# A change to a kernel

A Trainium2 kernel in raw Bass. Each change is traced through the code before it is run; then its result is given, and at the end why.

## The inputs

From the reference program:

~~~python
D_MODEL = 1024
BATCH = 1
SEQ = 512
DEPTH = 2
N_A_LAYERS = DEPTH // 2
N_B_LAYERS = DEPTH - N_A_LAYERS
GLA_HEADS = 4
GLA_DK = D_MODEL // 2 // GLA_HEADS
GLA_DV = D_MODEL // GLA_HEADS
GLA_GATE_RANK = 16
GLA_GATE_NORM = 16.0
GLA_CHUNK = 64
FOX_HEADS = 16
FOX_DH = D_MODEL // FOX_HEADS
FOX_BLOCK = 128
N_EXPERTS = 16
N_GROUPS = 4
EXPERTS_PER_GROUP = N_EXPERTS // N_GROUPS
TOP_K = 2
D_EXPERT = D_MODEL // 2
ALPHA = float((2 * DEPTH) ** 0.25)
BETA = float((8 * DEPTH) ** -0.25)
LN_EPS = 1e-5
RMS_EPS = 1e-6
kernel_name = "yoco_gla_fox_grouped_moe_deepnorm"
_drawn_inputs = setup_inputs
def setup_inputs(seed: int = 0) -> dict:
    key = jax.random.key(seed)
    ks = jax.random.split(key, 24)
    def nrm(k, shape, scale):
        return jax.random.normal(k, shape, jnp.float32) * scale
    HK = GLA_HEADS * GLA_DK
    HV = GLA_HEADS * GLA_DV
    FD = FOX_HEADS * FOX_DH
    s_in = D_MODEL ** -0.5
    x = nrm(ks[0], (BATCH, SEQ, D_MODEL), 1.0)
    gla_w_in = jnp.concatenate([
        nrm(ks[1], (N_A_LAYERS, D_MODEL, 2 * HK), s_in),
        nrm(ks[2], (N_A_LAYERS, D_MODEL, HV), s_in * BETA),
        nrm(ks[3], (N_A_LAYERS, D_MODEL, HV + GLA_GATE_RANK), s_in),
    ], axis=-1)
    gla_w_gk = nrm(ks[4], (N_A_LAYERS, GLA_GATE_RANK, HK), GLA_GATE_RANK ** -0.5)
    gla_b_gk = nrm(ks[5], (N_A_LAYERS, HK), 0.1)
    gla_norm_g = 1.0 + nrm(ks[6], (N_A_LAYERS, GLA_DV), 0.02)
    gla_w_out = nrm(ks[7], (N_A_LAYERS, HV, D_MODEL), (HV ** -0.5) * BETA)
    kv_w = jnp.concatenate([
        nrm(ks[8], (D_MODEL, FD), s_in),
        nrm(ks[9], (D_MODEL, FD), s_in * BETA),
        nrm(ks[10], (D_MODEL, FOX_HEADS), s_in),
    ], axis=-1)
    forget_bias = jax.random.uniform(ks[11], (FOX_HEADS,), jnp.float32, minval=1.0, maxval=4.0)
    fox_w_qg = nrm(ks[12], (N_B_LAYERS, D_MODEL, 2 * FD), s_in)
    fox_w_out = nrm(ks[13], (N_B_LAYERS, FD, D_MODEL), (FD ** -0.5) * BETA)
    router_w = nrm(ks[14], (D_MODEL, N_EXPERTS), s_in)
    router_bias = nrm(ks[15], (N_EXPERTS,), 0.01)
    moe_w_gate = nrm(ks[16], (DEPTH, N_EXPERTS, D_MODEL, D_EXPERT), s_in)
    moe_w_up = nrm(ks[17], (DEPTH, N_EXPERTS, D_MODEL, D_EXPERT), s_in)
    moe_w_down = nrm(ks[18], (DEPTH, N_EXPERTS, D_EXPERT, D_MODEL), (D_EXPERT ** -0.5) * BETA)
    ln_g = 1.0 + nrm(ks[19], (DEPTH, 2, D_MODEL), 0.02)
    ln_b = nrm(ks[20], (DEPTH, 2, D_MODEL), 0.02)
    return {"x": x, "gla_w_in": gla_w_in, "gla_w_gk": gla_w_gk, "gla_b_gk": gla_b_gk,
            "gla_norm_g": gla_norm_g, "gla_w_out": gla_w_out, "kv_w": kv_w,
            "forget_bias": forget_bias, "fox_w_qg": fox_w_qg, "fox_w_out": fox_w_out,
            "router_w": router_w, "router_bias": router_bias, "moe_w_gate": moe_w_gate,
            "moe_w_up": moe_w_up, "moe_w_down": moe_w_down, "ln_g": ln_g, "ln_b": ln_b}
def setup_inputs(seed=0):
    import zlib
    import numpy as np
    out = dict(_drawn_inputs(seed))
    spreads = {}
    factors = {'gla_norm_g': 2.938}
    for name, (base, spread) in spreads.items():
        noise = np.random.default_rng([zlib.crc32(name.encode()), seed]).standard_normal(out[name].shape)
        drawn = base * np.exp(spread * noise) if base else spread * noise
        out[name] = __import__('jax').numpy.asarray(drawn.astype(out[name].dtype))
    for name, factor in factors.items():
        out[name] = (out[name] * factor).astype(out[name].dtype)
    return out
~~~

## The kernel

This version passes the check below. Parts that the changes do not touch are left out, as marked.

~~~python
from contextlib import ExitStack
import concourse.bass as bass
from concourse import mybir
F32 = mybir.dt.float32
F32R = mybir.dt.float32r
BF16 = mybir.dt.bfloat16
I32 = mybir.dt.int32
U32 = mybir.dt.uint32
ALU = mybir.AluOpType
ACT = mybir.ActivationFunctionType
AX = mybir.AxisListType
P = 128
BANK = 512
class Steps:
    def __init__(self, sem):
        self.sem, self.n = sem, 0
    def mark(self, ins):
        self.n += 1
        ins.then_inc(self.sem, 1)
    def settle(self, eng):
        eng.wait_ge(self.sem, self.n)
def yoco_trunk(nc, x, gla_w_in, gla_w_gk, gla_b_gk, gla_norm_g, gla_w_out, kv_w, forget_bias, fox_w_qg,
               fox_w_out, router_w, router_bias, moe_w_gate, moe_w_up, moe_w_down, ln_g, ln_b, out):
    _, S, D = x.shape
    DEPTH, E, _, DE = moe_w_gate.shape
# ... lines 26 to 31 left out
    DH = fox_w_out.shape[1] // H_B
# ... lines 33 to 35 left out
    T = S // P
    TABLES = 6
    K = D // P
    KE = DE // P
# ... lines 40 to 42 left out
    BIG = float(4 * S)
# ... lines 44 to 50 left out
    CHUNKS = 4
    GLA_PIECES = 8
    FOX_PIECES = 10
    gla0, fox0 = 0, GLA_PIECES
# ... lines 55 to 62 left out
    HALF = K * BANK // 2
# ... lines 64 to 68 left out
    for e_ in range(E + 1):
        if e_ < E:
            turns += [("gate", e_), ("up", e_)]
        if e_ >= 1:
# ... lines 73 to 78 stand in the diff
        L, p = (0, n) if n < fox0 else (1, n - fox0)
        return L, p, 2 * p % PAIRED, (2 * p + 1) % PAIRED
    def released_for(n, high):
        L, p, lo_slot, hi_slot = mix_piece(n)
        if p >= (1 if high else 3):
            return before_mix[L] + p - (1 if high else 2)
        return 0
    ctx = ExitStack()
    with ctx:
        def sb(name, shape, dt=F32):
            return ctx.enter_context(nc.sbuf_tensor(name, shape, dt))
        def sem(name):
            return ctx.enter_context(nc.semaphore(name))
# ... lines 92 to 94 left out
        H = sb("resid", [P, T, D])
        hT_hi = sb("featT", [P, K, S], F32R)
        hT_lo = ring_r[:, RING - 1, :].rearrange("p (k n) -> p k n", k=K)
        arena_at = -(-nc.sbuf_base // 32) * 32
# ... lines 99 to 107 left out
        slot1 = sb("slot1", [P, P])
# ... lines 109 to 113 left out
        row_id = sb("row_id", [P, T])
# ... lines 115 to 132 left out
        ps = ctx.enter_context(nc.psum_tensor("ps", [P, 8, BANK], F32))
        def at(off, *dims):
            n = 1
            for d in dims:
                n *= d
            v = arena[:, off:off + n]
            if len(dims) == 2:
                v = v.rearrange("p (a b) -> p a b", a=dims[0])
            if len(dims) == 3:
                v = v.rearrange("p (a b c) -> p a b c", a=dims[0], b=dims[1])
            return v
# ... lines 144 to 159 left out
        cumT = at(6144, S)
        kq = at(10240, 3, 2, S)
        o_hi = nc.alloc_sbuf_tensor_at("o_hi", [P, 8, S], F32R, offset=arena_at + 4 * 10240)[:, :, :]
        v_b = at(14336, T, D)
        o_lo = nc.alloc_sbuf_tensor_at("o_lo", [P, T, D], F32R, offset=arena_at + 4 * 14336)[:, :, :]
        rmin = at(18432, 64)
        rsum = at(18496, 64)
        rinv = at(18560, 64)
        f_log, f_tmp = rmin, rinv
        xg = at(2048, 2, D)
        Hp = at(2048, T, D)
# ... lines 171 to 176 stand in the diff
        spare = hT_hi[:, :, :].rearrange("p k s -> p (k s)")
        onehot = spare[:, 0:2 * BANK].rearrange("p (a n) -> p a n", a=2)
        coneh = spare[:, 2 * BANK:3 * BANK]
        info = spare[:, 3 * BANK:3 * BANK + T * E * 4].rearrange("p (t e c) -> p t e c", t=T, c=4)
        rt = [at(14656 + 64 * n, T, E) for n in range(12)]
        rs = [at(14656 + 64 * 12 + 16 * n, T, GROUPS) for n in range(8)]
        rv = [at(14656 + 64 * 14 + 4 * n, T) for n in range(8)]
        total = at(14656 + 64 * 14 + 32, E)[0:1, :]
# ... lines 185 to 188 left out
        w_free = sem("w_free")
        w_high, w_low = sem("w_high"), sem("w_low")
# ... lines 191 to 195 left out
        proj_done = sem("proj_done")
        ev_act, ev_dve = sem("ev_act"), sem("ev_dve")
# ... lines 198 to 216 left out
        hot, tbl_done, tbl_ev = sem("hot"), sem("tbl_done"), sem("tbl_ev")
        gathered = [sem("gathered0"), sem("gathered1")]
        scattered = [sem("scattered0"), sem("scattered1")]
        xt_done, xt_ev = sem("xt_done"), sem("xt_ev")
        silu_done, hid_done, y_ev = sem("silu_done"), sem("hid_done"), sem("y_ev")
        ht_done, ht_high, ht_ev, xt_high = (sem(n) for n in ("ht_done", "ht_high", "ht_ev", "xt_high"))
        c_copy, c_rank, c_hot, c_tbl, c_idx, c_gat, c_xt, c_xe = (
            sem("cold_" + n) for n in ("copy", "rank", "hot", "tbl", "idx", "gathered", "xt", "xt_ev"))
# ... lines 225 to 230 stand in the diff
        cum_put = [sem("cum_put0"), sem("cum_put1")]
        sc_done, sc_masked, sc_min, p_done, p_norm, pt_done, pt_ev, pv_done, pv_ev = (
# ... lines 233 to 257 left out
        U_FOX = len(units)
# ... lines 259 to 261 left out
        U_PAIRS = len(units)
        PIECE_K, PIECE_Q, PIECE_G = (fox0 + 2, fox0 + 5), (fox0 + 3, fox0 + 6), (fox0 + 4, fox0 + 7)
# ... lines 264 to 271 left out
        for p, t in OUT_ORDER:
            plan("ob", fox0 + 8 + p, (p, t), "dve")
# ... lines 274 to 279 stand in the diff
            return held[-1] if held else None
        def ends_piece(u):
            return all(x_[1] != units[u][1] for x_ in units[u + 1:])
        halves_of = [(u, h) for u in range(U_PAIRS + 2, U_OUT) for h in range(2)]
# ... lines 284 to 299 left out
        def taken(u):
            e = units[u][3]
            return (ev_act if e == "act" else ev_dve), sum(1 for x_ in units[:u + 1] if x_[3] == e)
# ... lines 303 to 307 left out
        TP_X, TP_MIX, TP_RT, TP_L0 = 0, [1], [2, 4], 3
        def turn_bank(turn, t, kk):
            return (2 * t) % 6 + kk if turn == TP_X else kk
        def split_chunk(n, q):
            _, _, lo_slot, hi_slot = mix_piece(n)
            c = slice(q * (K * BANK // CHUNKS), (q + 1) * (K * BANK // CHUNKS))
            return ring[:, lo_slot, c], ring_r[:, hi_slot, c], ring_r[:, lo_slot, c]
# ... lines 315 to 320 left out
        def half_views(L, n):
            slot, c = half_slot(L, n)
            turn = (n % HIGH_HALVES) // 2
            high = high_arena[:, n % 2, :] if turn == 0 else ring_r[:, (4, 5)[turn - 1], c]
# ... lines 325 to 327 left out
        def _(sp):
            for t in range(T):
                sp.dma_start(H[:, t, :], x[0, t * P:(t + 1) * P, :]).then_inc(x_loaded[t], 16)
            def load(slot, src):
                dst = ring[:, slot, :].rearrange("p (k n) -> p k n", k=src.shape[1])
                sp.dma_start(dst, src).then_inc(w_loaded[slot], 16)
            def cols(w, c):
                return w[:, c * BANK:(c + 1) * BANK].rearrange("(k p) n -> p k n", p=P)
            def straight(n0, srcs):
                for m, src in enumerate(srcs):
# ... lines 338 to 355 stand in the diff
                for n in range(HALVES):
                    kind, e = turns[n // 2]
                    h = n % 2
                    if n < 2:
                        sp.wait_ge(w_free, before_moe[L] - 2)
                    elif n < RAW_HALVES:
                        sp.wait_ge(w_free, before_moe[L])
                    else:
                        sp.wait_ge(half_used, half_count(L, n - RAW_HALVES))
# ... lines 365 to 377 left out
            for t in range(T):
                sp.wait_ge(ln_ready, 3 * T + t + 1)
                sp.dma_start(out[0][t * P:(t + 1) * P, :], H[:, t, :]).then_inc(stored, 16)
            sp.wait_ge(stored, 16 * T)
        @block.gpsimd
        def _(pool):
            own = Steps(pool_step)
            last_row = pool.to_reg(S - 1)
            n_const = [0]
            def const(ins):
                n_const[0] += 1
                ins.then_inc(consts, 1)
            def settle():
                pool.wait_ge(consts, n_const[0])
# ... lines 392 to 422 left out
            def inverse_deviation(N, t):
                pool.wait_ge(ln_stats, N * T + t + 1)
                pool.tensor_tensor(ln_r[:, t, 1:2], ln_r[:, t, 0:1], half[:, 0:1], ALU.pow).then_inc(ln_rstd, 1)
            def shift(t):
                pool.wait_ge(lnp_loaded, 64 * DEPTH)
                pool.wait_ge(ln_scaled, t + 1)
                pool.tensor_tensor(H[:, t, :], H[:, t, :], ln_p[:, 1, :], ALU.add).then_inc(ln_ready, 1)
            def layer_norm_rows(N):
                for s in range(T + 1):
                    if s < T:
                        inverse_deviation(N, s)
                    if s >= 1:
                        pool.wait_ge(ln_ready, N * T + s)
# ... lines 436 to 441 left out
            def gather(dst, rows, done):
                pool.sem_inc(moves, 1)
                pool.indirect_dma_start(out=dst, out_offset=None, in_=h_rows,
                                        in_offset=bass.IndirectOffsetOnAxis(ap=rows, axis=0),
                                        bounds_check=last_row, oob_is_err=False).then_inc(done, 16)
            def scatter(src, rows, done):
                pool.sem_inc(moves, 1)
                pool.indirect_dma_start(out=sum_rows, out_offset=bass.IndirectOffsetOnAxis(ap=rows, axis=0),
                                        in_=src, in_offset=None, bounds_check=last_row, oob_is_err=False,
                                        compute_op=ALU.add).then_inc(done, 16)
            def experts(L):
# ... lines 453 to 460 left out
                for e in range(3):
                    pool.wait_ge(tbl_ev, 2 * (E * L + e + 1))
                    if e == 2:
# ... lines 464 to 475 stand in the diff
                        pool.wait_ge(xt_done, 2 * (E * L + e + 2))
                        gather(xg[:, (e + 3) % 2, :], tokv[:, (e + 3) % TABLES, 0:1], gathered[(e + 3) % 2])
                pool.wait_ge(counted, L + 1)
# ... lines 479 to 485 stand in the diff
                            before = pool.value_load(parts[0:1, bass.ds(e, 1)], min_val=0, max_val=6 * E + 1)
                            with pool.Fori(0, 3) as m:
# ... lines 488 to 500 left out
                with pool.Else():
                    pool.nop()
# ... lines 503 to 508 stand in the diff
                if L == DEPTH - 1:
                    shift(T - 1)
# ... lines 511 to 534 left out
        def _(pe):
# ... lines 536 to 545 left out
            def products(o, left, right, k, n_k=K):
                pe.matmul(o, left[0], right[0], start=k == 0, stop=False)
                pe.matmul(o, left[0], right[1], start=False, stop=False)
                return pe.matmul(o, left[1], right[0], start=False, stop=k == n_k - 1)
            def hT_block(k, cols):
                return hT_hi[:, k, cols], hT_lo[:, k, cols]
            def unit(u, frees=0, ks=range(K)):
                kind, piece, blk, _ = units[u]
                if ks[0] == 0 and bank_before(u) is not None:
                    pe.wait_ge(*taken(bank_before(u)))
# ... lines 556 to 560 left out
                for k in ks:
                    if first and k % (K // CHUNKS) == 0:
                        pe.wait_ge(w_low, CHUNKS * piece + k // (K // CHUNKS) + 1)
                    if kind in ("qa", "ka", "qb", "kb", "gb"):
                        f = slice(blk % 4 * P, (blk % 4 + 1) * P)
                        mm = products(o, (w_hi[:, k, f], w_lo[:, k, f]), hT_block(k, slice(0, S)), k)
                    elif kind == "ob":
# ... lines 568 to 571 left out
                        mm = products(o, left, (w_hi[:, k, :], w_lo[:, k, :]), k)
                    else:
                        t = blk[1]
                        mm = products(o, hT_block(k, slice(t * P, (t + 1) * P)), (w_hi[:, k, :], w_lo[:, k, :]), k)
# ... lines 576 to 581 stand in the diff
                          ).then_inc(w_free, frees)
            def narrow(t, w):
                n = 2 * w.shape[3]
                for k in range(K):
                    for m, part in enumerate(hT_block(k, slice(t * P, (t + 1) * P))):
# ... lines 587 to 626 left out
            def experts(L):
# ... lines 628 to 637 left out
                def turn_rows(src, done):
                    for kk in range(2):
# ... lines 640 to 642 left out
                        mm.then_inc(done, 1)
                def hidden_of(e):
                    return xgT[:, 0, :, 0:BANK] if e == E - 1 else hidT
# ... lines 646 to 649 left out
                def wide(o, left, kind, e):
                    for h in range(2):
                        n = half_of(kind, e, h)
                        pe.wait_ge(half_low, half_count(L, n))
                        _, high, low = (v.rearrange("p (k f) -> p k f", k=K // 2) for v in half_views(L, n))
                        for m in range(K // 2):
                            k = h * (K // 2) + m
                            rows = slice(k * P, (k + 1) * P)
                            mm = products(o, (left[:, 0, rows], left[:, 1, rows]), (high[:, m, :], low[:, m, :]), k)
                        mm.then_inc(half_used, 1)
                def down(e):
                    for h in range(2):
                        n = half_of("down", e, h)
                        pe.wait_ge(half_low, half_count(L, n))
                        _, high, low = (v.rearrange("p (k f) -> p k f", k=KE // 2) for v in half_views(L, n))
                        for m in range(KE // 2):
                            k = h * (KE // 2) + m
# ... lines 667 to 673 stand in the diff
                pe.wait_ge(rt_ready, L + 1)
                for e in range(3):
                    pe.wait_ge(hot, E * L + e + 1)
                    if e:
                        pe.wait_ge(tbl_ev, 2 * (E * L + e))
                    table(e, onehot[:, e % 2, :]).then_inc(tbl_done, 1)
                pe.wait_ge(gathered[0], 16 * (8 * L + 1))
                turn_rows(xg[:, 0, :], xt_done)
                for e in range(E + 1):
# ... lines 683 to 692 left out
                    if e == E - 1:
                        pe.wait_ge(ht_ev, E * L + e)
                        pe.wait_ge(hid_done, E * L + e + 1)
# ... lines 696 to 702 stand in the diff
                        pe.wait_ge(hid_done, E * L + e + 1)
                        turn_hidden(hid).then_inc(ht_done, 1)
                    if e + 3 < E:
                        pe.wait_ge(hot, E * L + e + 4)
                        pe.wait_ge(tbl_ev, 2 * (E * L + e + 3))
                        table(e + 3, onehot[:, (e + 3) % 2, :]).then_inc(tbl_done, 1)
                pe.wait_ge(counted, L + 1)
# ... lines 710 to 715 stand in the diff
                            before = pe.value_load(parts[0:1, bass.ds(e, 1)], min_val=0, max_val=6 * E + 1)
                            w_gate, w_up, w_down = (
                                ring[:, slot, :].rearrange("p (k n) -> p k n", k=k)
                                for slot, k in zip(COLD_SLOTS, (K, K, KE)))
                            with pe.Fori(0, 3) as m:
# ... lines 721 to 739 left out
                                for b in range(2):
                                    for k in range(KE):
                                        mm = pe.matmul(ps[:, 4 + b, :], chidT[:, k * P:(k + 1) * P],
                                                       w_down[:, k, b * BANK:(b + 1) * BANK],
# ... lines 744 to 750 left out
                        pe.nop()
                    pe.nop()
# ... lines 753 to 758 stand in the diff
                transpose_tile(TP_X, t, H)
            pe.wait_ge(par_low, 1)
            pe.wait_ge(tp_dve, 2 * T)
            for k in range(K):
                mm = products(ps[0:RANK, 6, :], (gkf[:, k, 0, :], gkf[:, k, 1, :]), hT_block(k, slice(0, S)), k)
# ... lines 764 to 784 left out
            for s in (ev_act, ev_dve):
                pe.wait_ge(s, sum(1 for x_ in units[:U_GLA_TAIL] if x_[3] == ("act" if s is ev_act else "dve")))
            decay_sums(0)
            for h in range(H_A):
# ... lines 789 to 815 left out
                for t in range(T):
# ... lines 817 to 820 left out
                    mm = pe.matmul(bank, att[:, t, :], mix[:, t, h * DV:(h + 1) * DV], start=True, stop=False,
                                   skip_group_check=True)
# ... lines 823 to 853 left out
            def scores(s):
# ... lines 855 to 858 left out
                for a in range(2):
                    if s:
                        pe.wait_ge(sc_min, 2 * (s - 1) + a + 1)
                    rows = slice(a * DH, (a + 1) * DH)
# ... lines 863 to 874 left out
            def values(p):
# ... lines 876 to 880 left out
                for n in range(T):
                    for a in range(2):
                        c = p * P + a * DH
                        mm = pe.matmul(ps[a * DH:(a + 1) * DH, VALUE, n * P:S], v_b[:, n, c:c + DH],
                                       prob_t[:, a, n, n * P:S], start=n == 0, stop=n == T - 1,
                                       skip_group_check=True)
# ... lines 887 to 907 left out
        def _(act):
            own = Steps(act_step)
# ... lines 910 to 930 left out
            def split(n, chunks=range(CHUNKS)):
                L, p, lo_slot, _ = mix_piece(n)
                for q in chunks:
                    if q == 0:
                        act.wait_ge(w_loaded[lo_slot], 16 * landed[n])
                        if released_for(n, True):
                            act.wait_ge(w_free, released_for(n, True))
                    w, high, _ = split_chunk(n, q)
                    act.copy(high, w).then_inc(w_high, 1)
            def take_tile(turn, t):
                for kk in range(2):
                    act.wait_ge(tp_done, 8 * turn + 2 * t + kk + 1)
                    act.copy(hT_hi[:, 4 * kk:4 * kk + 4, t * P:(t + 1) * P],
                             ps[:, turn_bank(turn, t, kk), :].rearrange("p (k n) -> p k n", k=4)).then_inc(tp_act, 1)
            def take(u):
# ... lines 946 to 950 left out
                if kind == "qa":
                    ins = act.copy(q_a[:, blk, :], src)
                elif kind == "va":
                    ins = act.copy(mix[:, blk[1], blk[0] * BANK:(blk[0] + 1) * BANK], src)
                elif kind == "vb":
                    ins = act.copy(v_b[:, blk[1], blk[0] * BANK:(blk[0] + 1) * BANK], src)
                elif kind == "qb":
                    if blk >= 3:
                        act.wait_ge(sc_done, 8 * (blk - 2))
                    ins = act.mul(kq[:, blk % 3, 1, :], src, -float(DH) ** -0.5)
                elif kind == "gb":
                    if blk >= 2:
                        act.wait_ge(o_gated, blk - 1)
                    ins = act.activation(gate_b[:, blk % 2, :], src, ACT.Tanh, scale=0.5)
# ... lines 965 to 998 left out
            def high_half(L, n):
# ... lines 1000 to 1006 left out
                w, high, _ = half_views(L, n)
                act.copy(high, w).then_inc(half_high, 1)
            def experts(L):
# ... lines 1010 to 1012 left out
                def take_rows(e):
                    for kk in range(2):
                        act.wait_ge(xt_done, 2 * (E * L + e) + kk + 1)
                        act.copy(xgT[:, e % 2, 0, kk * BANK:(kk + 1) * BANK], ps[:, kk, :]).then_inc(xt_high, 1)
# ... lines 1017 to 1020 left out
                for t in range(T):
                    act.wait_ge(h_scaled, T * L + t + 1)
                    act.dma_start(sum_rows[t * P:(t + 1) * P, :], H[:, t, :]).then_inc(sums_begun, 16)
                take_rows(0)
                def take_hidden(e):
                    act.wait_ge(ht_done, E * L + e + 1)
                    dst = xgT[:, 0, 0, 0:BANK] if e == E - 1 else hidT[:, 0, :]
                    act.copy(dst, ps[:, 6, :]).then_inc(ht_high, 1)
                for e in range(E + 1):
# ... lines 1030 to 1045 left out
                        take_hidden(e)
                        high_half(L, half_of("down", e, 1))
# ... lines 1048 to 1056 stand in the diff
                most = act.value_load(counts[0:1, E:E + 1], min_val=0, max_val=S)
                with act.If(most > P):
                    with act.Fori(0, E) as e:
                        n_rows = act.value_load(counts[0:1, bass.ds(e, 1)], min_val=0, max_val=S)
                        with act.If(n_rows > P):
# ... lines 1062 to 1066 left out
                            with act.Fori(0, 3) as m:
                                c = before + m
                                for kk in range(2):
                                    act.wait_ge(c_xt, c * 2 + kk + 1)
                                    act.copy(cxgT[:, kk * BANK:(kk + 1) * BANK], ps[:, kk, :]).then_inc(c_xe, 1)
# ... lines 1072 to 1076 left out
                                act.copy(cyb[:, 0:BANK], ps[:, 4, :]).then_inc(c_ya, 1)
# ... lines 1078 to 1085 left out
                if L == DEPTH - 1:
                    for t in range(T):
                        act.wait_ge(ln_centred, t + 1)
                        act.wait_ge(ln_rstd, (2 * L + 1) * T + t + 1)
                        act.mul(H[:, t, :], H[:, t, :], ln_r[:, t, 1:2]).then_inc(ln_scaled, 1)
# ... lines 1091 to 1121 left out
            def exps(h):
                b = h % 2
                for m in range(2):
# ... lines 1125 to 1129 left out
                    for dst, part, sign in ((e_bc, 0, 1.0), (k_inv, 0, -1.0), (k_end, 1, 1.0)):
                        act.activation(dst[:, b, cols].rearrange("p (t n) -> p t n", t=2), src[:, :, part, :],
                                       ACT.Exp, scale=sign).then_inc(bc_exp, 1)
            exps(0)
            for h in range(H_A):
                if h + 1 < H_A:
                    exps(h + 1)
                split(gla0 + 5, range(h, h + 1))
# ... lines 1138 to 1142 left out
                                   accum_out=ssq[:, t * H_A + h:t * H_A + h + 1]).then_inc(sq_done, 1)
            tail(0)
# ... lines 1145 to 1153 stand in the diff
            own.mark(act.activation(f_tmp, f_tmp, ACT.Exp, scale=-1.0))
            own.settle(act)
            act.activation(f_tmp, f_tmp, ACT.Ln, bias=1.0).then_inc(fl_ln, 1)
            for p in range(2):
                for t in range(T):
                    take(U_FOX + T * p + t)
                if p == 1:
                    act.wait_ge(cum_done, 1)
                    act.copy(cumT[0:H_B, :], ps[0:H_B, VALUE, :]).then_inc(cum_ev, 1)
                split(fox0 + 2 + p)
            def part_high(p):
# ... lines 1165 to 1167 left out
                act.copy(pair_high(p).rearrange("p (t n) -> p t n", t=T), pair_tokens(v_b, p)).then_inc(o_high, 1)
# ... lines 1169 to 1209 left out
        def _(dve):
            own = Steps(dve_step)
# ... lines 1212 to 1219 left out
            def split(n, chunks=range(CHUNKS)):
                for q in chunks:
                    dve.wait_ge(w_high, CHUNKS * n + q + 1)
                    w, high, low = split_chunk(n, q)
                    dve.tensor_tensor(low, w, high.bitcast(F32), ALU.subtract).then_inc(w_low, 1)
            def low_half(L, n):
                dve.wait_ge(half_high, half_count(L, n))
                w, high, low = half_views(L, n)
                dve.tensor_tensor(low, w, high.bitcast(F32), ALU.subtract).then_inc(half_low, 1)
            def take_tile(turn, t):
                for kk in range(2):
                    dve.wait_ge(tp_act, 2 * (4 * turn + t) + kk + 1)
                    block = slice(4 * kk, 4 * kk + 4), slice(t * P, (t + 1) * P)
                    dve.tensor_tensor(hT_lo[:, block[0], block[1]],
                                      ps[:, turn_bank(turn, t, kk), :].rearrange("p (k n) -> p k n", k=4),
                                      hT_hi[:, block[0], block[1]].bitcast(F32), ALU.subtract).then_inc(tp_dve, 1)
            def take(u):
# ... lines 1237 to 1241 left out
                if kind == "ka":
                    ins = dve.tensor_copy(k_a[:, blk, :], src)
                elif kind == "va":
                    ins = dve.tensor_copy(mix[:, blk[1], blk[0] * BANK:(blk[0] + 1) * BANK], src)
                elif kind == "vb":
                    ins = dve.tensor_copy(v_b[:, blk[1], blk[0] * BANK:(blk[0] + 1) * BANK], src)
                elif kind == "kb":
                    if blk >= 3:
                        dve.wait_ge(sc_done, 8 * (blk - 2))
                    ins = dve.tensor_copy(kq[:, blk % 3, 0, :], src)
                ins.then_inc(ev_dve, 1)
            def statistics(N, t):
                for p in range(2):
                    own.mark(dve.bn_stats(ln_bn[:, t, p, :], H[:, t, p * BANK:(p + 1) * BANK]))
                own.settle(dve)
                do(dve.bn_aggr(ln_mv[:, t, :], ln_bn[:, t, :, :].rearrange("p a b -> p (a b)")))
                dve.tensor_scalar(ln_r[:, t, 0:1], ln_mv[:, t, 1:2], LN_EPS, None, ALU.add).then_inc(ln_stats, 1)
            def centre(N, t):
                dve.wait_ge(lnp_loaded, 32 * (N + 1))
                ins = dve.scalar_tensor_tensor(out=H[:, t, :], in0=H[:, t, :], scalar=ln_mv[:, t, 0:1],
                                               in1=ln_p[:, 0, :], op0=ALU.subtract, op1=ALU.mult)
                if N == 2 * DEPTH - 1:
                    ins.then_inc(ln_centred, 1)
                else:
                    do(ins)
            def scale(N, t):
                dve.wait_ge(ln_rstd, N * T + t + 1)
                if N % 2:
                    dst, src, shift = H[:, t, :], H[:, t, :], ln_p[:, 1, :]
                else:
                    dst, src, shift = (blocks(Hp[:, t, :], K), dealt(H[:, t, :], K),
                                       dealt(ln_p[:, 1, :], K))
                dve.scalar_tensor_tensor(out=dst, in0=src, scalar=ln_r[:, t, 1:2], in1=shift,
                                         op0=ALU.mult, op1=ALU.add).then_inc(ln_ready, 1)
            def tail(L):
# ... lines 1277 to 1292 left out
                def add(t):
                    for p in range(2):
                        u = u0 + 8 + 2 * t + p
                        dve.wait_ge(proj_done, u + 1)
                        hp = H[:, t, p * BANK:(p + 1) * BANK]
# ... lines 1298 to 1391 left out
            def experts(L):
# ... lines 1393 to 1398 left out
                def take_rows(e):
                    for kk in range(2):
                        c = slice(kk * BANK, (kk + 1) * BANK)
                        dve.wait_ge(xt_high, 2 * (E * L + e) + kk + 1)
                        dve.tensor_tensor(xgT[:, e % 2, 1, c], ps[:, kk, :], xgT[:, e % 2, 0, c].bitcast(F32),
                                          ALU.subtract).then_inc(xt_ev, 1)
# ... lines 1405 to 1416 left out
                for e in range(E + 1):
# ... lines 1418 to 1428 left out
                    if e < E:
                        dve.wait_ge(silu_done, E * L + e + 1)
                        dve.wait_ge(half_used, half_count(L, half_of("up", e, 1)))
                        dve.wait_ge(tbl_ev, 2 * (E * L + e + 1))
                        dve.wait_ge(ht_done, E * L + e)
                        dve.scalar_tensor_tensor(out=blocks(hid, KE), in0=dealt(silu, KE),
                                                 scalar=tokg[:, e % TABLES:e % TABLES + 1],
                                                 in1=dealt(ps[:, 3, :], KE),
                                                 op0=ALU.mult, op1=ALU.mult).then_inc(hid_done, 1)
# ... lines 1438 to 1444 left out
                    if e < E:
                        dve.wait_ge(ht_high, E * L + e + 1)
                        pair = xgT[:, 0, :, 0:BANK] if e == E - 1 else hidT
                        dve.tensor_tensor(pair[:, 1, :], ps[:, 6, :], pair[:, 0, :].bitcast(F32),
                                          ALU.subtract).then_inc(ht_ev, 1)
                    if e == E - 1:
                        low_half(L, half_of("down", e, 1))
# ... lines 1452 to 1460 stand in the diff
                with dve.If(most > P):
                    with dve.Fori(0, E) as e:
                        n_rows = dve.value_load(counts[0:1, bass.ds(e, 1)], min_val=0, max_val=S)
                        with dve.If(n_rows > P):
# ... lines 1465 to 1467 left out
                            with dve.Fori(0, 3) as m:
# ... lines 1469 to 1471 left out
                                dve.tensor_scalar(cold_rank[:, :], cold_rank[:, :], -float(P), None,
                                                  ALU.add).then_inc(c_rank, 1)
# ... lines 1474 to 1478 left out
                                dve.tensor_scalar(coneh[:, s * P:(s + 1) * P], slot1[:, :],
                                                  cold_rank[:, s:s + 1], None, ALU.is_equal).then_inc(c_hot, 1)
# ... lines 1481 to 1485 left out
                                dve.scalar_tensor_tensor(out=blocks(chid, KE), in0=dealt(csilu, KE),
                                                         scalar=cold_gate[:, 0:1], in1=dealt(ps[:, 3, :], KE),
                                                         op0=ALU.mult, op1=ALU.mult).then_inc(c_hid, 1)
# ... lines 1489 to 1491 left out
                                dve.tensor_copy(cyb[:, BANK:2 * BANK], ps[:, 5, :]).then_inc(c_yd, 1)
# ... lines 1493 to 1495 left out
                        dve.nop()
                    dve.nop()
# ... lines 1498 to 1516 stand in the diff
            dve.memset(gr_in, 1.0).then_inc(gr_ev, 1)
            z_t = states.rearrange("p a b -> p (a b)").rearrange("p (t n) -> p t n", t=T)
# ... lines 1519 to 1521 left out
            take_tile(TP_X, 0)
            take_tile(TP_X, 1)
            split_narrow(0)
            take_tile(TP_X, 2)
            take_tile(TP_X, 3)
# ... lines 1527 to 1541 left out
            for t in range(T):
                dve.wait_ge(z_ln, t + 1)
                dve.tensor_tensor(gk[:, t, :], gk[:, t, :], z_t[:, t, :], ALU.subtract).then_inc(gk_ready, 1)
# ... lines 1545 to 1549 left out
            def decay(h):
                b = h % 2
                dve.wait_ge(bc_exp, 6 * (h + 1))
                dve.scalar_tensor_tensor(out=q_a[:, h, :], in0=q_a[:, h, :], scalar=float(DK) ** -0.5,
                                         in1=e_bc[:, b, :], op0=ALU.mult, op1=ALU.mult).then_inc(decayed, 1)
                for v in (k_inv, k_end):
                    dve.tensor_tensor(v[:, b, :], v[:, b, :], k_a[:, h, :], ALU.mult).then_inc(decayed, 1)
            dve.wait_ge(*taken(H_A - 1))
            dve.wait_ge(*taken(2 * H_A - 1))
# ... lines 1559 to 1667 left out
            for s in range(T + 1):
                for m in ((0, 1, 2), (3, 4), (5, 6), (7,), ())[s]:
# ... lines 1670 to 1672 left out
                    hp = H[:, t, p * BANK:(p + 1) * BANK]
# ... lines 1674 to 1686 left out
def one_hots4(dve, e, dst, done, ranks, slot1):
    T = ranks.shape[1]
    for s in range(T):
        ins = dve.tensor_scalar(dst[:, s * P:(s + 1) * P], slot1[:, :], ranks[:, s, e:e + 1], None, ALU.is_equal)
# ... lines 1691 to 1711 left out
~~~

## The check

Each version is built for the chip and then run in the instruction-level simulator with its race detector on. The run must end, and the outputs must be finite and agree with the reference within bounds. A version can fail by a data race, a semaphore race, a deadlock, NaN or inf, wrong values, a read of memory that it has not written, or a refusal by the build. The simulator fills memory that was never written with NaN and refuses most reads of bytes that still belong to an earlier tile. The race detector takes semaphore waits and drains, with what follows from them, as order. Queue order serves between TensorE's matmuls and transposes, except in the row-tile case below; on another engine it does not order a compute instruction's write after an earlier compute instruction's read, whatever the distance. It also counts as data races, when nothing orders them, two engines on one PSUM bank and 32-partition quadrant, reads included; two matmuls from different row tiles of one tiling mode into one bank and quadrant; and two Pool instructions in which different Q7 cores both read or both write the same 16 partitions, the cores being counted from each operand's start partition. A wait on an engine's compute instruction covers its earlier compute instructions. Most reads of SBUF or PSUM bytes last written under another tensor's name are refused, padding included.

## Change 1, to the kernel above

~~~diff
--- before.py
+++ after.py
@@ -73,6 +73,8 @@
             turns.append(("down", e_ - 1))
     def half_of(kind, e, h):
         return 2 * turns.index((kind, e)) + h
+    def result_bank(e):
+        return 2 if e == E - 1 else 4
     def half_count(L, n):
         return L * HALVES + n + 1
     def mix_piece(n):
@@ -171,6 +173,11 @@
         hid, silu = at(4096, BANK), at(4608, BANK)
         hidT, high_arena, xgT = hidT_r[:, :, :], high_r[:, :, :], xgT_r[:, :, :, :]
         yb = at(15744, 2, D)
+        y_hi = nc.alloc_sbuf_tensor_at("y_hi", [P, 2, D], F32R, offset=arena_at + 4 * 15744)[:, :, :]
+        y_lo = nc.alloc_sbuf_tensor_at("y_lo", [P, 2, D], F32R, offset=arena_at + 4 * 8192)[:, :, :]
+        tokf, tokc, tile_base = at(18200, 2), at(18208, 2, T), at(18224, T)
+        SCATTERED = E - 2
+        SUM_BANKS = ((0, 1), (6, 7), (4, 5), (2, 3))
         cxg, chid, csilu, chidT = at(2048, D), at(4096, BANK), at(4608, BANK), at(5120, BANK)
         cxgT, cyb = at(6144, D), at(7168, D)
         dummy = at(18000, P)
@@ -225,6 +232,7 @@
         c_gu, c_silu, c_hid, c_ht, c_he, c_y, c_ya, c_yd, c_sca = (
             sem("cold_" + n) for n in ("gate_up", "silu", "hid", "ht", "ht_ev", "y", "y_act", "y_dve", "scattered"))
         h_scaled, sums_begun = sem("h_scaled"), sem("sums_begun")
+        y_low, sum_hot, summed = sem("y_low"), sem("sum_hot"), sem("summed")
         sums_loaded = [sem(f"sums_loaded{n}") for n in range(T)]
         fl_done, fl_z, fl_ln, f_ready, cum_done, cum_ev, cum_stored = (
             sem(n) for n in ("fl_done", "fl_z", "fl_ln", "f_ready", "cum_done", "cum_ev", "cum_stored"))
@@ -274,6 +282,8 @@
         def unit_of(kind, blk):
             return next(u for u, x_ in enumerate(units) if x_[0] == kind and x_[2] == blk)
         def bank_of(u):
+            if U_FOX <= u < U_PAIRS:
+                return (7, 4, 5, 2, 3, 4, 5, 2)[u - U_FOX]
             return (u - U_PAIRS) % 2 if U_PAIRS <= u < U_OUT else 2 + u % 4
         def bank_before(u):
             held = [v for v in range(u) if bank_of(v) == bank_of(u)]
@@ -338,18 +348,18 @@
                     n = n0 + m
                     if n == 1:
                         sp.wait_ge(par_loaded, 16 * 7)
+                    if n == fox0:
+                        load_sums(0)
                     if n in (fox0, fox0 + 1):
                         held = [m for m in range(HALVES) if half_slot(0, m)[0] == mix_piece(n)[2]]
                         sp.wait_ge(half_used, half_count(0, held[-1]))
-                    if n == fox0 + 2:
-                        load_sums(0)
                     if released_for(n, False):
                         sp.wait_ge(w_free, released_for(n, False))
                     load(mix_piece(n)[2], src)
             def load_sums(L):
                 sp.wait_ge(cold_end, L + 1)
                 for done in scattered:
-                    sp.wait_ge(done, 16 * 8 * (L + 1))
+                    sp.wait_ge(done, 16 * (SCATTERED // 2) * (L + 1))
                 for t in range(T):
                     sp.dma_start(H[:, t, :], sum_rows[t * P:(t + 1) * P, :]).then_inc(sums_loaded[t], 16)
             def experts(L):
@@ -464,12 +474,12 @@
                         pool.wait_ge(xt_done, 2 * (E * L + 1))
                     gather(xg[:, e % 2, :], tokv[:, e, 0:1], gathered[e % 2])
                 for e in range(E + 1):
-                    if e >= 1:
+                    if 1 <= e <= SCATTERED:
                         pool.wait_ge(y_ev, 2 * (E * L + e))
                         if e == 1:
                             pool.wait_ge(sums_begun, 16 * T * (L + 1))
                         else:
-                            pool.wait_ge(scattered[e % 2], 16 * (8 * L + (e - 2) // 2 + 1))
+                            pool.wait_ge(scattered[e % 2], 16 * (SCATTERED // 2 * L + (e - 2) // 2 + 1))
                         scatter(yb[:, (e - 1) % 2, :], tokv[:, (e - 1) % TABLES, 1:2], scattered[(e - 1) % 2])
                     if e + 3 < E:
                         pool.wait_ge(tbl_ev, 2 * (E * L + e + 4))
@@ -479,7 +489,7 @@
                 most = pool.value_load(counts[0:1, E:E + 1], min_val=0, max_val=S)
                 with pool.If(most > P):
                     for n in range(2):
-                        pool.wait_ge(scattered[n], 16 * 8 * (L + 1))
+                        pool.wait_ge(scattered[n], 16 * (SCATTERED // 2) * (L + 1))
                     with pool.Fori(0, E) as e:
                         n = pool.value_load(counts[0:1, bass.ds(e, 1)], min_val=0, max_val=S)
                         with pool.If(n > P):
@@ -503,6 +513,11 @@
                 pool.nop()
                 pool.sem_inc(cold_end, 1)
                 for t in range(T):
+                    if L == 0 and t < 2:
+                        for q in (2 * t, 2 * t + 1):
+                            pool.wait_ge(w_high, CHUNKS * fox0 + q + 1)
+                            w, high, low = split_chunk(fox0, q)
+                            pool.tensor_tensor(low, w, high.bitcast(F32), ALU.subtract).then_inc(w_low, 1)
                     inverse_deviation(2 * L + 1, t)
                     if L == DEPTH - 1 and t:
                         shift(t - 1)
@@ -576,6 +591,8 @@
                 if ks[-1] == K - 1:
                     mm.then_inc(proj_done, 1)
                     if frees:
+                        if u == U_FOX + T - 1:
+                            pe.wait_ge(*taken(U_FOX))
                         marker(frees)
             def marker(frees):
                 pe.matmul(ps[:, 7, BANK - 2:BANK], ident[:, :], ident[:, 0:2], start=True, stop=True
@@ -667,7 +684,7 @@
                             rows = slice(k * P, (k + 1) * P)
                             for b in range(2):
                                 c = slice(b * BANK, (b + 1) * BANK)
-                                mm = products(ps[:, 4 + b, :], (hidden_of(e)[:, 0, rows], hidden_of(e)[:, 1, rows]),
+                                mm = products(ps[:, result_bank(e) + b, :], (hidden_of(e)[:, 0, rows], hidden_of(e)[:, 1, rows]),
                                               (high[:, m, c], low[:, m, c]), k, KE)
                         mm.then_inc(half_used, 1)
                 pe.wait_ge(rt_info, 2 * (L + 1))
@@ -696,7 +713,7 @@
                         turn_hidden(hid).then_inc(ht_done, 1)
                     if e >= 1:
                         pe.wait_ge(ht_ev, E * L + e)
-                        if e >= 2:
+                        if 2 <= e < E:
                             pe.wait_ge(y_ev, 2 * (E * L + e - 1))
                         down(e - 1)
                     if e < E - 1:
@@ -710,6 +727,7 @@
                 most = pe.value_load(counts[0:1, E:E + 1], min_val=0, max_val=S)
                 with pe.If(most > P):
                     pe.wait_ge(y_ev, 2 * E * (L + 1))
+                    pe.wait_ge(y_low, 4 * (L + 1))
                     with pe.Fori(0, E) as e:
                         n_rows = pe.value_load(counts[0:1, bass.ds(e, 1)], min_val=0, max_val=S)
                         with pe.If(n_rows > P):
@@ -753,6 +771,23 @@
                 with pe.Else():
                     pe.nop()
                 pe.nop()
+                def gather_sum(t, a):
+                    for b in range(2):
+                        for v in (y_hi, y_lo):
+                            mm = pe.matmul(ps[:, SUM_BANKS[t][b], :], onehot[:, a, t * P:(t + 1) * P],
+                                           v[:, a, b * BANK:(b + 1) * BANK], start=a == 0 and v is y_hi,
+                                           stop=a == 1 and v is y_lo, skip_group_check=True)
+                    return mm
+                pe.wait_ge(sum_hot, 2 * (L + 1))
+                pe.wait_ge(tbl_ev, 2 * E * (L + 1))
+                pe.wait_ge(y_low, 4 * L + 2)
+                for t in range(T - 1):
+                    gather_sum(t, 0)
+                pe.wait_ge(y_low, 4 * (L + 1))
+                for t in range(T - 1):
+                    gather_sum(t, 1).then_inc(summed, 1)
+                gather_sum(T - 1, 0)
+                gather_sum(T - 1, 1).then_inc(summed, 1)
             pe.wait_ge(consts, 17)
             for t in range(T):
                 pe.wait_ge(x_loaded[t], 16)
@@ -1048,9 +1083,11 @@
                     if e >= 1:
                         act.wait_ge(half_used, half_count(L, half_of("down", e - 1, 1)))
                         if e >= 3:
-                            act.wait_ge(scattered[(e - 1) % 2], 16 * (8 * L + (e - 1) // 2))
+                            act.wait_ge(scattered[(e - 1) % 2], 16 * (SCATTERED // 2 * L + (e - 1) // 2))
+                        dst = y_hi if e > SCATTERED else yb
                         for b in range(2):
-                            act.copy(yb[:, (e - 1) % 2, b * BANK:(b + 1) * BANK], ps[:, 4 + b, :]).then_inc(y_ev, 1)
+                            act.copy(dst[:, (e - 1) % 2, b * BANK:(b + 1) * BANK], ps[:, result_bank(e - 1) + b, :]
+                                     ).then_inc(y_ev, 1)
                     if e < E - 1:
                         take_hidden(e)
                 act.wait_ge(counted, L + 1)
@@ -1145,9 +1182,10 @@
             router(0)
             experts(0)
             split(fox0)
-            split(fox0 + 1)
             for t in range(T):
                 take_tile(TP_L0, t)
+                if t == 2:
+                    split(fox0 + 1)
             act.wait_ge(fl_z, 1)
             own.mark(act.activation(f_tmp, f_tmp, ACT.Abs))
             own.settle(act)
@@ -1452,9 +1490,29 @@
                     if e + 3 < E:
                         dve.wait_ge(tbl_done, E * L + e + 4)
                         if e >= 3:
-                            dve.wait_ge(scattered[(e - 3) % 2], 16 * (8 * L + (e - 3) // 2 + 1))
-                        m = (e + 3) % TABLES
+                            dve.wait_ge(scattered[(e - 3) % 2], 16 * (SCATTERED // 2 * L + (e - 3) // 2 + 1))
+                        m, a = (e + 3) % TABLES, (e + 3) % 2
+                        if e + 3 >= SCATTERED:
+                            own.mark(dve.tensor_scalar(tokf[:, a:a + 1], ps[:, 7, 0:1], BIG + 1.0, None, ALU.add))
+                            own.mark(dve.tensor_scalar(tile_base, row_id[:, :], row_id[:, 0:1], -1.0,
+                                                       ALU.subtract, ALU.mult))
                         take_table(tokv[:, m, :], tokg[:, m:m + 1], tbl_ev)
+                        if e + 3 >= SCATTERED:
+                            own.settle(dve)
+                            own.mark(dve.tensor_scalar(tokc[:, a, :], tile_base, tokf[:, a:a + 1], None, ALU.add))
+                    if e == E - 1:
+                        own.settle(dve)
+                        for a in range(2):
+                            for t in range(T):
+                                ins = dve.tensor_scalar(onehot[:, a, t * P:(t + 1) * P], slot1[:, :],
+                                                        tokc[:, a, t:t + 1], None, ALU.is_equal)
+                            ins.then_inc(sum_hot, 1)
+                    if e > SCATTERED:
+                        for b in range(2):
+                            c = slice(b * BANK, (b + 1) * BANK)
+                            dve.wait_ge(y_ev, 2 * (E * L + e - 1) + b + 1)
+                            dve.tensor_tensor(y_lo[:, (e - 1) % 2, c], ps[:, result_bank(e - 1) + b, :],
+                                              y_hi[:, (e - 1) % 2, c].bitcast(F32), ALU.subtract).then_inc(y_low, 1)
                     if e == 3:
                         count_parts(L)
                 most = dve.value_load(counts[0:1, E:E + 1], min_val=0, max_val=S)
@@ -1498,19 +1556,28 @@
                 with dve.Else():
                     dve.nop()
                 dve.nop()
-                if L == 0:
-                    split(fox0)
-                    split(fox0 + 1)
                 N = 2 * L + 1
-                for s in range(T + 1):
-                    if s < T:
-                        dve.wait_ge(sums_loaded[s], 16 * (L + 1))
-                        statistics(N, s)
-                        centre(N, s)
-                        if L == 0:
-                            scale(N, s)
+                def add_sums(t):
+                    dve.wait_ge(sums_loaded[t], 16 * (L + 1))
+                    dve.wait_ge(summed, T * L + t + 1)
+                    for p in range(2):
+                        hp = H[:, t, p * BANK:(p + 1) * BANK]
+                        own.mark(dve.tensor_tensor(hp, hp, ps[:, SUM_BANKS[t][p], :], ALU.add))
+                add_sums(0)
+                for s in range(T):
+                    own.settle(dve)
+                    statistics(N, s)
                     if s >= 1 and L == 0:
                         take_tile(TP_L0, s - 1)
+                    if s + 1 < T:
+                        add_sums(s + 1)
+                    centre(N, s)
+                    if L == 0:
+                        scale(N, s)
+                if L == 0:
+                    take_tile(TP_L0, T - 1)
+                    dve.wait_ge(w_low, CHUNKS * (fox0 + 1))
+                    split(fox0 + 1)
             dve.wait_ge(consts, 17)
             own.mark(dve.tensor_copy(upto_b[:, :], upto[:, :]))
             own.mark(dve.tensor_copy(ones_b[:, :], one[:, :].to_broadcast([P, P])))
~~~

### Trace

1. Hunks in order.
- `result_bank(e)`: PSUM banks 4,5, or 2,3 for expert 15.
- New views: `y_hi` over `yb` (arena 15744..17792), `y_lo` at 8192..10240, `tokf`/`tokc`/`tile_base` at 18200..18228; `SCATTERED` = 14; `SUM_BANKS`.
- New semaphores `y_low`, `sum_hot`, `summed`.
- `bank_of` for the vb units: 7,4,5,2,3,4,5,2.
- SP: `load_sums(0)` moves ahead of piece 8; scatter counts drop to 7 per buffer.
- Pool: 14 scatters, and four low-half subtractions of piece 8.
- PE: a wait before one marker, down result banks, cold-path waits, `gather_sum`.
- ACT: `y_hi` copies; `split(fox0 + 1)` after tile 2.
- DVE: token columns, one-hots, `y_lo`, `add_sums`, reordered norm.

2. Scatter counts. Pool scatters at e=1..14, experts 0..13, seven per buffer. First trips: e=2 waits `scattered[0]` for 16*(7L+1), expert 0. Last: e=14 waits `scattered[0]` for 16*(7L+7), expert 12. ACT at e=15 waits `scattered[0]` for 16*(7L+7), so `yb[0]` is free for `y_hi[0]`; at e=16 `scattered[1]` for 16*(7L+7), expert 13. DVE's last table reuse, e=12, waits `scattered[1]` for 16*(7L+5), expert 9, whose slot 3 is 15 % 6. `load_sums` and the cold branch wait 7 per layer. The base 7L agrees everywhere.

3. Does DVE's or PE's e loop deadlock? PE at e=15 waits `y_ev` 2(16L+14), which is expert 13's copies, and runs `down(14)` into 4,5. ACT at e=15 then copies to `y_hi[0]`, and DVE waits 2(16L+14)+b+1 for it. DVE has already done `low_half(L, half_of("down", 15, 1))` in that trip, so PE's `down(15)` lacks nothing. At e=16 PE takes no `y_ev` wait, and writes banks 2,3. Those held gate and up of expert 15; `ht_ev` 16L+16 follows `hid_done`, which follows `silu_done`. Both old readers are finished.

4. Is the two-reader access to one bank ordered? ACT reads bank 4, increments, then reads 5; DVE reads 4 only after that increment, and 5 after the next. Each bank is read in turn, then `y_low` rises by 2 at e=15 and 2 at e=16, four per layer, as PE's 4L+2 and 4(L+1) expect.

5. Does `y_lo` land on live bytes? The declarations of `high_r` and `xgT_r` are left out; `y_lo` at 8192..10240 is the second half of `high_arena`. It last holds expert 15's up weights, half 1, read by its products at PE e=15. `down(14)` follows those on PE and the `y_ev` wait follows `down(14)`, so the reads are over. Expert 15's hidden pair is in `xgT[:, 0, :, 0:BANK]`, off these bytes. `Hp` ends at 6144 and `cyb` at 8192, so neither reaches `y_lo`. PE reads `y_hi` and `y_lo` under the names that wrote them.

6. New small columns. `dummy` ends at 18128 and `rmin` starts at 18432; `v_b` and `o_lo` do cover 18200..18228, but they are used between `experts(0)` and `experts(1)`. `tile_base` is rewritten at e=12 after `tokc` of e=11 read it: is that write-after-read ordered? In trip 12 DVE waits `ht_high`, which follows `ht_done`, which follows PE's wait for the `hid_done` of trip 12, itself behind the e=11 read. That chain covers it. The reads after writes are covered by `own.settle(dve)`.

7. Values of the one-hots. `tile_base` is -(row_id[t]-row_id[0]), hence -128t if `row_id` steps by 128. If table column 0 is token - BIG, `tokf` is token+1, and an empty slot gives 2049; minus at most 384 this never equals a `slot1` value of 1..128. `take_table` and the filling of `info`, `row_id` and `slot1` are left out; the added BIG + 1.0 fits an offset token column. The matmul contracts slots: left [slot, token], right [slot, 512], giving token rows of 512 columns in one bank. Gates are already in `hid`. Rows beyond 128 per expert remain with the cold scatter.

8. One-hot overwrite: DVE at e=15 writes both `onehot` halves. Table 15 read one at PE e=12, and DVE waited `tbl_done` 16L+16 there. `coneh` begins at 2*BANK, past both halves. The later `hT_hi` writes by ACT wait `tp_done`, behind all of `gather_sum` on PE.

9. `gather_sum` banks, hot path. Tiles 0..2 use 0,1,6,7,4,5. Banks 0,1 were emptied for expert 15's projections; the exact PE wait is left out. Bank 6 is covered by `ht_ev`, bank 7 by `tbl_ev` 2E(L+1), including DVE's earlier `tokf` read. Banks 4,5 are covered by `y_low` 4L+2. Tile 3 uses 2,3 after `y_low` 4(L+1). Each bank gets start once, on a=0 with `y_hi`, then three accumulating products per bank. No marker falls between a=0 and a=1 in bank 7.

10. Cold path: after the last cold trip ACT reads bank 4 and DVE bank 5, and `gather_sum(2, 0)` writes them. Nothing added waits for `c_ya` or `c_yd`. Whether PE already waits inside the trip lies in left-out lines, and the branch runs only if an expert has over 128 of 1024 assignments over 16 experts, mean 64. This is a possible race, not shown.

11. Norm on DVE. `add_sums(t)` waits the DMA and `summed` 4L+t+1; PE increments tiles 0,1,2, then 3. `own.settle` at the next s precedes `bn_stats`. For L=0 the sums of tile s+1 are read before `scale(N, s)`. The transposes write banks 0,1 only after `ln_ready` of tile 0, so the sum in 0,1 is read. Of DVE's norm, `take_tile(TP_L0, s-1)` in trip s needs only `scale` of trip s-1, so no cycle there.

12. Pool splits. `w_high` 33..36 come from ACT's `split(fox0)`, right after its experts; SP loads piece 8 after `cold_end`, which Pool has raised. ACT there needs nothing from DVE's norm. Pool then increments `w_low` 33..36, and DVE waits 36 before its own 37..40, so the two incrementers are ordered. Pool touches SBUF only, and all chunks start at partition 0. DVE reaches `ln_rstd` of tile 1 after Pool's chunks 2,3, with no back edge. ACT's `split(fox0 + 1)` before tile 3 waits loads and the old `w_free` value.

13. vb banks. Unit U_FOX goes to bank 7, where `bank_before` finds nobody. Its earlier user is the tile 1 sum, read in `add_sums(1)`, which precedes `scale` of tile 0 and hence any transpose of that turn. Banks 4,5 are read by `add_sums(2)` before `scale` of tile 1; banks 2,3 before `scale` of tile 2. So even interleaved units are covered. The marker writes columns 510..511 of bank 7; `pe.wait_ge(*taken(U_FOX))` covers ACT's read. ACT reaches that take after `fl_z`; if the forget projection came after unit U_FOX+3 on PE this would hang, but those lines are left out.

14. Weighing. Every printed count agrees, and the aliases have their readers finished. The open items are the cold banks 4,5, the marker wait and column 0 of the table, none shown to fail. The riskiest new access is PE's write of the sum banks over result banks 4,5, closed in the hot path by `pe.wait_ge(y_low, 4 * L + 2)`. The forecast is a pass.

Verdict before the run: it passes the check (chance of passing: 75 in 100).

### Result

The version passed the check. It also gave the right result on a Trainium2 chip.

## Why change 1 passed

A near version failed with a data race:

~~~text
PsumBankConflict: PSUM bank conflict (core 0): DVE READ(ps) and the earlier PE WRITE(ps) both use PSUM bank 7, partitions 0-31, and nothing orders them: the earlier instruction is PE instruction #2730 and engine DVE is only synchronized with PE instructions through #2705.
Prior Instruction I-4374 :  PE Matmult out=[dt.float32@ps_set+4094:[[4096, 128], [1, 2]]] in=[dt.float32@ident_set:[[128, 128], [1, 2]], dt.float32@ident_set:[[128, 128], [1, 128]]] start_tensor_calc=True stop_tensor_calc=True tile_size=(128, 128) tile_position=(0, 0)  update:S[w_free]++1
[cut]
~~~

From that version to this one:

~~~diff
--- before.py
+++ after.py
@@ -592,4 +592,6 @@
                     mm.then_inc(proj_done, 1)
                     if frees:
+                        if u == U_FOX + T - 1:
+                            pe.wait_ge(*taken(U_FOX))
                         marker(frees)
             def marker(frees):
~~~

The change sends unit `U_FOX` to bank 7 through `return (7, 4, 5, 2, 3, 4, 5, 2)[u - U_FOX]`. That is also the bank of `marker`, which writes `ps[:, 7, BANK - 2:BANK]`. Columns 510 and 511 of bank 7 start at 7*512 + 510 = 4094, the offset in the message, and that instruction updates `w_free`.

The marker after unit `U_FOX + T - 1` comes while bank 7 may still be in use by a reader of another engine. The near version lacked `pe.wait_ge(*taken(U_FOX))`, and the detector found a DVE read of bank 7 with PE #2730 unordered, DVE being synchronized only through #2705. The passing version adds that wait before the marker, so the unit's evacuation is over first.

The message does not name the DVE instruction. It is likely the evacuation of `U_FOX`, or a DVE read that the evacuation follows; the plan of the units and the heads of `take` are left out. The rule comes from the check: two engines on one bank and quadrant need an order, reads included. The PSUM page says the same of the chip, where such a collision raises an error. Queue order on PE cannot supply it.

The sum banks are kept apart from the result banks by `pe.wait_ge(y_low, 4 * L + 2)` and `pe.wait_ge(y_low, 4 * (L + 1))`. No run of a version without them is shown.

The trace in hindsight. Steps 13 and 9 carried the forecast: 13 found the marker wait, 9 the sum banks. In 13, "covers ACT's read" names the wrong engine for the race met: the message names a DVE read. The printed ACT loop does call `take` on `U_FOX`, but the head of `take` is left out. Step 14 ranked the sum banks above the marker, the place the near version failed.

Steps 5, 7, 9, 10 and 13 leaned partly on left-out lines. The result settles the feared `fl_z` hang and the table column for these inputs. Whether the cold branch ran is not shown, so the doubt over banks 4 and 5 after a cold trip stays open.

To carry over. When a result moves to another PSUM bank, list the small helper writes into that bank too, such as a matmul that only carries a semaphore increment, and find the wait that puts each after the last read by another engine.
